# A change to a kernel

A Trainium2 kernel in raw Bass. Each change is traced through the code before it is run; then its result is given, and at the end why.

## The inputs

From the reference program:

~~~python
D_MODEL = 1024
BATCH = 1
SEQ = 256
DEPTH = 2
HEAD_DIM = 64
Q_BLOCK = 128
NSA_HEADS = 8
NSA_KV_HEADS = 2
CMP_LEN = 32
CMP_STRIDE = 16
CMP_HIDDEN = 256
SLC_LEN = 64
SLC_TOPN = 16
NSA_WINDOW = 512
FORCE_SCORE = 1e4
SB_HEADS = 4
SWA_HEADS = 4
SWA_KV_HEADS = 2
SWA_WINDOW = 128
NUM_BUCKETS = 32
MAX_DISTANCE = 128
N_BIAS_HEADS = NSA_HEADS + SWA_HEADS
D_FF = 2816
NORM_EPS = 1e-6
NEG_INF = -1e30
N_BRANCHES = 3
SPLIT_SIZES = (
    NSA_HEADS * HEAD_DIM,
    NSA_KV_HEADS * HEAD_DIM, NSA_KV_HEADS * HEAD_DIM,
    NSA_KV_HEADS * HEAD_DIM, NSA_KV_HEADS * HEAD_DIM,
    NSA_KV_HEADS * HEAD_DIM, NSA_KV_HEADS * HEAD_DIM,
    3 * NSA_HEADS,
    SB_HEADS * HEAD_DIM, SB_HEADS * HEAD_DIM, SB_HEADS * HEAD_DIM,
    SWA_HEADS * HEAD_DIM, SWA_KV_HEADS * HEAD_DIM, SWA_KV_HEADS * HEAD_DIM,
    N_BRANCHES * D_MODEL,
)
D_IN = sum(SPLIT_SIZES)
SPLIT_POINTS = tuple(int(p) for p in np.cumsum(SPLIT_SIZES)[:-1])
GRID_W = 64
CTX_LEN = 256
EPS = 1e-6
def setup_inputs(seed=0):
    out = dict(first_inputs(seed))
    for name, value in second_inputs(seed + 1).items():
        if name != "x":
            out[name + "_2"] = value
    return out
def setup_inputs(seed=0):
    import zlib
    import numpy as np
    out = dict(_drawn_inputs(seed))
    spreads = {}
    factors = {'ffn1_norm': 3.906,
     'mix_norm': 3.49,
     'nsa_q_norm': 8.0,
     'nsa_k_norm': 8.0,
     'swa_q_norm': 8.0,
     'swa_k_norm': 8.0,
     'swa_sinks': 62.592,
     'ffn2_norm': 4.733,
     'norm_mix_g_2': 4.305,
     'norm_mlp_g_2': 25.041,
     'hy_conv_b_2': 4.547,
     'attn_sink_2': 8.0,
     'final_g_2': 20.576,
     'ret_log_rate_2': 27.712,
     'od_w_in_2': 8.0,
     'od_w_out_2': 8.0}
    for name, (base, spread) in spreads.items():
        noise = np.random.default_rng([zlib.crc32(name.encode()), seed]).standard_normal(out[name].shape)
        drawn = base * np.exp(spread * noise) if base else spread * noise
        out[name] = jnp.asarray(drawn.astype(out[name].dtype))
    for name, factor in factors.items():
        out[name] = (out[name] * factor).astype(out[name].dtype)
    return out
~~~

## The kernel

This version passes the check below. Parts that the changes do not touch are left out, as marked.

~~~python
import concourse.bass as bass
from concourse import mybir
from contextlib import ExitStack
import numpy as np
F32 = mybir.dt.float32
F32R = mybir.dt.float32r
ALU = mybir.AluOpType
ACT = mybir.ActivationFunctionType
AX = mybir.AxisListType
NEG = -1e30
EPS = 1e-6
MARKS = []
DEBUG = None
DBG_NC = None
class Queue:
    def __init__(self, sem):
        self.sem, self.items, self.n, self.seen = sem, [], 0, {}
    def wait(self, *after):
        for token in after:
            if isinstance(token, list):
                self.wait(*token)
            elif token is not None and self.seen.get(token[0].name, 0) < token[1]:
                self.seen[token[0].name] = token[1]
                self.items.append((None, token))
    def put(self, instruction, *after):
        self.wait(*after)
        self.items.append((instruction, None))
    def op(self, instruction, *after):
        self.wait(*after)
        self.n += 1
        self.items.append((instruction, (self.sem, 1)))
        return (self.sem, self.n)
    def dma(self, instruction, sem, *after):
        self.wait(*after)
        self.items.append((instruction, (sem[0], 16)))
        sem[1] += 16
        return (sem[0], sem[1])
    def last(self):
        return (self.sem, self.n)
# ... lines 40 to 63 left out
    blk = np.kron(np.eye(2), np.full((64, 64), 1 / 64)).astype(np.float32)
# ... lines 65 to 116 left out
LOW = AHEAD * (2048 + 4096) + 8192
HIGH = 53200 - LOW
def build(nc, t, out):
    ctx = ExitStack()
    with ctx:
        plain, rounded = [], []
        for i, n in enumerate((LOW, HIGH)):
            at = (nc.sbuf_base + 31) // 32 * 32
            plain.append(ctx.enter_context(nc.sbuf_tensor(f"plain{i}", [128, n], F32)))
            rounded.append(nc.alloc_sbuf_tensor_at(f"rounded{i}", [128, n], F32R, offset=at))
        mem = dict(f=plain, r=rounded,
                   banks=[ctx.enter_context(nc.psum_tensor(f"bank{i}", [128, 512], F32)) for i in range(8)],
                   flat=nc.dram_tensor("bias_rows", [12, 128 * 512], F32, kind="Internal"))
        sems = {}
        def sem(name):
            if name not in sems:
                sems[name] = ctx.enter_context(nc.semaphore(name))
            return sems[name]
        order = program(t, out, mem, sem, None)[1]
        queues, _ = program(t, out, mem, sem, order)
        block = ctx.enter_context(nc.Block())
        @block.sync
        def _(eng):
            queues["sp"].run(eng)
        @block.tensor
        def _(eng):
            queues["pe"].run(eng)
        @block.scalar
        def _(eng):
            queues["act"].run(eng)
        @block.vector
        def _(eng):
            queues["dve"].run(eng)
        @block.gpsimd
        def _(eng):
            queues["pool"].run(eng)
def program(t, out, mem, sem, order):
    queues = {n: Queue(sem(f"s_{n}")) for n in ("pe", "act", "dve", "pool", "sp")}
    pe, act, dve, pool, sp = (queues[n] for n in ("pe", "act", "dve", "pool", "sp"))
    MARKS.clear()
    def dump(name, ap, n):
        if DEBUG is not None and order is not None:
# ... lines 159 to 163 left out
            tk = load(d, ap, [sem("dbg_" + name), 0], [q.last() for q in (pe, act, dve, pool)])
            for q in (pe, act, dve, pool, sp):
                q.wait(tk)
    def mark(name):
        MARKS.append((name, sum(1 for x in pe.items if x[0])))
        if DEBUG is not None and order is not None and not name.startswith("  "):
# ... lines 170 to 173 left out
            tk = load(d.rearrange("p (c n) -> p c n", c=8)[:, :, 0:w_], X[:, :, 0:w_], [sem("dbg_" + name), 0], [q.last() for q in (pe, act, dve, pool)])
            for q in (pe, act, dve, pool, sp):
                q.wait(tk)
    banks, flat = mem["banks"], mem["flat"]
# ... lines 178 to 186 left out
    top, END = [LOW], LOW + HIGH
    def take(n):
        a = words(top[0], n)
        top[0] += n
        assert top[0] <= END, top[0]
        return a
# ... lines 193 to 196 left out
    def grid(_t, **kw):
        (k, v), = kw.items()
        return _t.rearrange(f"p ({k} n) -> p {k} n", **{k: v})
    turn = [0]
    freed = [None] * 8
    def bank():
        i = turn[0] % 7
        turn[0] += 1
        return banks[i], i, freed[i]
    slot_sem = [[sem(f"s_raw{i}"), 0] for i in range(AHEAD)]
# ... lines 207 to 209 left out
    def load_raw(m):
# ... lines 211 to 213 left out
        for lo, hi, off, n, k, src in parts:
            dst = raw[lo:hi, off:off + n]
            if callable(k):
                dst = k(dst)
            elif k > 1:
                dst = dst.rearrange("p (k n) -> p k n", k=k)
            units[m] = sp.dma(lambda e, dst=dst, src=src: e.dma_start(dst, src), slot_sem[i], raw_free[i])
    def split_raw(m):
# ... lines 222 to 226 left out
        k1 = a_copy(split_words(o, width), raw, ready, split_free[i])
# ... lines 228 to 230 left out
    def bring_more():
        while order is not None:
            m, n = loaded[0], emitted[0]
            if m < len(order) and (m < AHEAD or (m - AHEAD in done if order[m - AHEAD][2] == "raw" else m - AHEAD < n)):
                load_raw(m)
                loaded[0] += 1
            elif n < m and (n < AHEAD or n - AHEAD in done) and not held[0]:
                split_raw(n)
                emitted[0] += 1
            else:
                return
    def hold():
        held[0] = True
    class Unit:
        def __init__(self, parts, width, kind="split"):
            held[0] = False
            bring_more()
            self.m, self.kind = taken[0], kind
            taken[0] += 1
            plan.append((parts, width, kind))
            self.i = self.m % AHEAD
            if order is not None:
                self.ready = units[self.m]
            else:
                self.ready = None
            self.width = width
            self.raw = words(RAW + 2048 * self.i, width)
# ... lines 258 to 260 left out
        def free(self, token):
# ... lines 262 to 265 left out
            done.add(self.m)
            bring_more()
    def gather(k, *parts, kind="split"):
        cols = sum(p[1] for p in parts)
        lots, at = [], 0
        for src, n in parts:
            lots.append((0, 128, 0, k * cols,
                         lambda d, at=at, n=n: d.rearrange("p (k n) -> p k n", k=k)[:, :, at:at + n],
                         src.rearrange("(k p) n -> p k n", p=128)))
            at += n
# ... lines 276 to 278 left out
    def unit(w, k0, k, c0, n, kind="split"):
        return gather(k, (w[k0 * 128:(k0 + k) * 128, c0:c0 + n], n), kind=kind)
# ... lines 281 to 283 left out
    def fence():
        tokens = [q.last() for q in (pe, act, dve, pool)]
        for q in (pe, act, dve, pool):
            q.wait(tokens)
        return tokens
    def mms(steps, *after):
        pe.wait(*after)
        for s in steps[:-1]:
            pe.put(lambda e, s=s: e.matmul(s[0], s[1], s[2], start=s[3], stop=s[4]), *s[5:])
        s = steps[-1]
        return pe.op(lambda e: e.matmul(s[0], s[1], s[2], start=s[3], stop=s[4]), *s[5:])
    def accumulate(dst, pairs, *after, first=True, last=True):
        n = len(pairs)
        return mms([(dst, p[0], p[1], first and i == 0, last and i == n - 1) + tuple(p[2:])
                    for i, p in enumerate(pairs)], *after)
    def split_sum(dst, pairs, *after, first=True, last=True):
# ... lines 300 to 302 left out
        return accumulate(dst, flat_, *after, first=first, last=last)
    def split_sums(tiles, *after):
        n = len(tiles[0][1])
        pe.wait(*after)
        for i in range(n):
            for dst, pairs in tiles:
                k = split_sum(dst, pairs[i:i + 1], first=i == 0, last=i == n - 1)
        return k
    def transposes(steps, *after):
        pe.wait(*after)
        for o, i in steps[:-1]:
            pe.put(lambda e, o=o, i=i: e.transpose(o, i, ident[0:i.shape[0], 0:i.shape[0]]))
        o, i = steps[-1]
        return pe.op(lambda e: e.transpose(o, i, ident[0:i.shape[0], 0:i.shape[0]]))
    def a_act(o, i, f, *after, bias=0.0, scale=1.0, accum=None):
        if accum is None:
            return act.op(lambda e: e.activation(o, i, f, bias=bias, scale=scale), *after)
        return act.op(lambda e: e.activation(o, i, f, bias=bias, scale=scale, accum_out=accum), *after)
    def a_copy(o, i, *after, scale=1.0):
        return act.op(lambda e: e.activation(o, i, ACT.Copy, scale=scale), *after)
    def tt(q, o, a, b, op, *after):
        return q.op(lambda e: e.tensor_tensor(o, a, b, op), *after)
    def ts(q, o, a, s1, s2, op0, op1, *after):
        if op1 is None:
# ... lines 327 to 330 left out
    def recip(o, a, *after):
        return dve.op(lambda e: e.reciprocal(o, a), *after)
    def d_copy(o, a, *after):
        return dve.op(lambda e: e.tensor_copy(o, a), *after)
    def load(dst, src, s, *after):
        return sp.dma(lambda e: e.dma_start(dst, src), s, *after)
    def split(hi_f, hi, lo, src, *after, q=None):
        k = a_copy(hi, src, *after)
        return [k, tt(q or dve, lo, src, hi_f, ALU.subtract, k, *after)]
    def rsqrt(r, m, tmp, *after):
        k = a_act(r, m, ACT.Sqrt, *after, bias=epsc)
        k = recip(r, r, k)
        k = tt(dve, tmp, r, r, ALU.mult, k, *after)
        k = stt(tmp, m, EPS, tmp, ALU.add, ALU.mult, k)
        k = ts(dve, tmp, tmp, -0.5, 1.5, ALU.mult, ALU.add, k)
        return tt(dve, r, r, tmp, ALU.mult, k)
    base = take(769)
    ident, blk64 = base[:, 0:128], base[:, 128:256]
    strict, valid0 = base[:, 256:384], base[:, 384:385]
    sbmask = base[:, 385:769]
# ... lines 351 to 357 stand in the diff
    adaA, adaB = take_split(160)[1:]
    X = grid(take(4096), c=8)
    rstd, sqs, sqt, ntmp = [None], [None], [None, None], [None, None]
    def scratch(n):
        rstd[0] = take(n)
        sqt[0], sqt[1] = take(n), take(n)
        ntmp[0], ntmp[1] = take(n), take(n)
        sqs[0] = ntmp[0]
        return top[0]
    BASE = top[0]
    PHASE = scratch(256)
    HSf = seen(HS, 8192).rearrange("p (a c n) -> p a c n", a=2, c=8)
    HSr = split_words(HS, 8192).rearrange("p (a c n) -> p a c n", a=2, c=8)
    def hx(k, lo, hi):
        return HSr[:, 0, k, lo:hi], HSr[:, 1, k, lo:hi]
    s_c = [sem("s_const"), 0]
    s_row = [sem("s_rows"), 0]
    s_x = [sem("s_x"), 0]
    s_flat = [[sem(f"s_flat{i}"), 0] for i in range(4)]
# ... lines 377 to 388 stand in the diff
        return a.rearrange("(c p) -> c p", p=128)
    at = 0
    for name, n in (("ffn1_norm", 16), ("mix_norm", 16), ("ffn2_norm", 16), ("norm_mix_g_2", 16),
                    ("norm_mlp_g_2", 16), ("final_g_2", 8), ("hy_conv_b_2", 12), ("hy_bias_2", 4),
                    ("c_2", 8), ("c_ctx_2", 8)):
        a = t[name]
        vec(0, at, name, rows1(a) if len(a.shape) == 1 else rowsof(a), n)
        at += n
    vec(1, 0, "ada_b_2", rowsof(t["ada_b_2"]), 96)
    vec(2, 0, "conv_w", t["hy_conv_w_2"].rearrange("a k (c p) -> (a k c) p", p=128), 36)
    at = 36
    vec(2, at, "cmp_pos", t["nsa_cmp_pos"].rearrange("l (m r) d -> (l m) (r d)", r=2), 32)
    at += 32
    for name in ("nsa_q_norm", "swa_q_norm", "nsa_k_norm", "swa_k_norm", "hy_freq_2", "hy_b1_2", "hy_b2_2"):
# ... lines 403 to 417 stand in the diff
    k4 = pool.op(lambda e: e.memset(epsc, EPS))
    k5 = pool.op(lambda e: e.memset(relx[32:33, :], 1.0), k4)
    pool.op(lambda e: e.memset(onec, 1.0), k5)
    def col(name, i=0, n=1):
        j = place[name] + i
# ... lines 423 to 429 stand in the diff
    ts(dve, nasinks, asinks, -1.0, None, ALU.mult, None)
    ka = a_act(lrate, lrate, ACT.Exp, row_tok)
    ts(dve, lrate, lrate, -1.0, None, ALU.mult, None, ka)
    cc = grid(take(16), c=8)
    ka = a_act(cc[:, :, 0], col("c_2", 0, 8), ACT.Silu, k)
    ka = a_act(cc[:, :, 1], col("c_ctx_2", 0, 8), ACT.Silu)
    zero = take(160)
    kp = pool.op(lambda e: e.memset(zero, 0.0))
    kz = a_copy(adaA, zero, kp)
    kz = a_copy(adaB, zero, kp)
# ... lines 440 to 442 left out
    ka = split(*ch, cc.rearrange("p k a -> p (k a)"), ka)
    chf, clf = (grid(seen(top[0] - 32 + 16 * a, 16), c=8) for a in range(2))
    a_copy(A4[:, :, 0:2], chf, ka, kz)
    a_copy(A4[:, :, 2:4], clf)
    a_copy(B4[:, :, 0:2], chf)
    def turn_in(src, o, *after):
        for tile in range(2):
            for g in range(2):
                b, i, fr = bank()
                k = transposes([(b[:, j * 128:j * 128 + 128], src[:, tile, (4 * g + j) * 128:(4 * g + j + 1) * 128])
# ... lines 453 to 486 stand in the diff
                self.free[c % 2] = self.sum = tt(pool, acc, acc, s, ALU.add, k, self.sum)
            else:
# ... lines 489 to 505 stand in the diff
            st.add(list(after))
        return st
    def rms(st, w, shift=None):
        fence()
        k = st.finish()
        r = rstd[0]
        n = st.hi - st.lo
        res = []
        tf = [None, None]
        for c in range(8):
            tmp = ntmp[c % 2][:, 0:n]
            hi_f, hi, lo = HSf[:, 0, c, 0:n], HSr[:, 0, c, 0:n], HSr[:, 1, c, 0:n]
# ... lines 518 to 521 left out
            if shift is None:
                kk = split(hi_f, hi, lo, tmp, kk, q=pool if c % 2 else dve)
            else:
                ka = [a_act(hi[:, 256 * s:256 * s + 256], tmp[:, 256 * s:256 * s + 256], ACT.Identity, kk[s],
                            bias=shift(c, s)) for s in range(n // 256)]
                kk = ka + [stt(lo[:, 256 * s:256 * s + 256], tmp[:, 256 * s:256 * s + 256], shift(c, s),
                               hi_f[:, 256 * s:256 * s + 256], ALU.add, ALU.subtract, ka[s]) for s in range(n // 256)]
            tf[c % 2] = kk
            res.append(kk)
        sums_done[0] = tf
        return res
    def ffn(l, name, st, filler=None):
        mark(f"{name}{l}")
        wg, wu, wd = (t[f"{name}_w_{n}"][l] for n in ("gate", "up", "down"))
        top[0] = PHASE
        hf, hr, lr = (grid(a, c=22) for a in take_split(22 * 256))
        sg = grid(take(4 * 256), c=4)
        hk = rms(st, lambda c, s: col(f"{name}_norm", l * 8 + c))
        sgf = [None] * 4
        hidk = [None] * 22
        for blk in range(11):
            g, u = unit(wg, 0, 8, blk * 256, 256), unit(wu, 0, 8, blk * 256, 256)
            bs = [bank(), bank()]
            tiles = [(bs[j][0][:, 0:256], [(g.part(k, j * 128), hx(k, 0, 256), hk[k]) for k in range(8)])
                     for j in range(2)]
            if blk == 0:
                k = split_sums(tiles, bs[0][2], bs[1][2], g.ready)
            else:
# ... lines 550 to 555 stand in the diff
                k = split_sum(b[:, 256:512], [(u.part(k, j * 128), hx(k, 0, 256)) for k in range(8)], u.ready)
                s = c % 4
                ka = a_act(sg[:, s, :], b[:, 0:256], ACT.Silu, k, sgf[s])
                freed[i] = kd = tt(dve, sg[:, s, :], sg[:, s, :], b[:, 256:512], ALU.mult, ka)
# ... lines 560 to 566 stand in the diff
            bs = [bank(), bank()]
            for k0, kn in ((0, 8), (8, 8), (16, 6)):
                u = unit(wd, k0, kn, blk * 256, 256)
                for j in range(2):
                    k = split_sum(bs[j][0][:, 0:256],
                                  [(u.part(kk, j * 128), (hr[:, k0 + kk, :], lr[:, k0 + kk, :]), hidk[k0 + kk])
                                   for kk in range(kn)], bs[j][2], u.ready, first=k0 == 0, last=k0 == 16)
                    if k0 == 16:
                        b, i, fr = bs[j]
                        o = blk * 2 + j
                        freed[i] = ko = stt(X[:, o, 0:256], b[:, 0:256], 0.5, X[:, o, 0:256], ALU.mult, ALU.add, k)
                        st.add(ko)
# ... lines 579 to 589 stand in the diff
        tmp = [take(256), take(256)]
        tf = [None, None]
        rest = None
        for blk in range(25):
            todo = rest
            if blk < 24:
                u = unit(t["ada_w_2"][l], 0, 8, blk * 256, 256)
                b, i, fr = bank()
                pairs = []
                for k in range(8):
                    wh, wl = u.part(k, 0, 256)
                    pairs += [(adaA[:, 4 * k:4 * k + 128], wh), (adaB[:, 4 * k:4 * k + 128], wl)]
                k = accumulate(b[:, 0:256], pairs, fr, u.ready)
                ka = a_copy(tmp[blk % 2][0:4, :], b[0:4, 0:256], k, tf[blk % 2])
                u.free(k)
                rest = (blk, b, i, ka)
            if todo is not None:
                n, b, i, k = todo
                s = n % 2
                tf[s] = k = transposes([(b[:, 256 + 4 * j:260 + 4 * j], tmp[s][0:4, j * 128:j * 128 + 128])
                                        for j in range(2)], k)
                v = b[:, 256:264].rearrange("p (j a) -> p j a", j=2)
                o = mods[:, 2 * n:2 * n + 2, :]
                bias = col("ada_b_2", l * 48 + 2 * n, 2).unsqueeze(2).to_broadcast([128, 2, 2])
                k = tt(dve, o, v[:, :, 0:2], bias, ALU.add, k)
                freed[i] = k = tt(dve, o, o, v[:, :, 2:4], ALU.add, k)
            yield
        stt(gm[:, 0:8, :], mods[:, 8:16, :], 1.0,
            col("norm_mix_g_2", l * 8, 8).unsqueeze(2).to_broadcast([128, 8, 2]), ALU.add, ALU.mult, k)
        stt(gm[:, 8:16, :], mods[:, 32:40, :], 1.0,
            col("norm_mlp_g_2", l * 8, 8).unsqueeze(2).to_broadcast([128, 8, 2]), ALU.add, ALU.mult, k)
    def softmax(v, nb, n, sb, st, k, bias, nsink=None, factor=None, ftok=None, bank_i=None):
        nm, rs, es = st[:, 0, 0:nb], st[:, 1, 0:nb], st[:, 2, 0:nb]
        src = v
        if bias is not None:
            k = tt(dve, sb, v, bias, ALU.add, k, ftok)
            freed[bank_i] = k
            src = sb
        k = dve.op(lambda e: e.tensor_reduce(nm, src, AX.X, ALU.max, negate=True), k)
        if nsink is not None:
            k = tt(dve, nm, nm, nsink, ALU.min, k)
        kx = k
        for j in range(nb):
            k = a_act(sb[:, j, :], src[:, j, :], ACT.Exp, kx, bias=nm[:, j:j + 1], accum=rs[:, j:j + 1])
        if bias is None:
            freed[bank_i] = k
        if nsink is not None:
            k2 = tt(dve, es, nm, nsink, ALU.subtract, kx)
            k2 = a_act(es, es, ACT.Exp, k2)
            k = tt(dve, rs, rs, es, ALU.add, k, k2)
        k = recip(rs, rs, k)
        if factor is not None:
# ... lines 642 to 645 left out
    def attend(jobs, fill):
        P = [take(512) for _ in range(2)]
        PT = [take(512) for _ in range(2)]
        ST = [grid(take(16), c=4) for _ in range(2)]
        pf, ptf = [None] * 2, [None] * 2
        out_bank = [None]
        def first(u, s):
            b, i, fr = bank()
            k = mms(u["scores"](b), fr, u.get("after"))
            v = grid(b[:, 0:u["nb"] * u["n"]], c=u["nb"])
            sb = grid(P[s][:, 0:u["nb"] * u["n"]], c=u["nb"])
            dve.wait(pf[s])
            act.wait(pf[s])
            u["pk"] = softmax(v, u["nb"], u["n"], sb, ST[s], k, u["bias"], u.get("nsink"),
                              u.get("factor"), u.get("ftok"), i)
            u["s"] = s
        def second(u):
# ... lines 663 to 667 left out
            freed[i] = u["tk"] = a_copy(PT[s][:, 0:n * 128], b[:, 0:n * 128], k, ptf[s])
        def third(u):
# ... lines 670 to 673 left out
            ptf[s] = k = mms(u["values"](b, PT[s]), u["tk"], fr, u.get("vafter"))
            if u["close"] is not None:
# ... lines 676 to 686 left out
    def mixer(l, st):
        mark(f"mix{l}")
        top[0] = PHASE
# ... lines 690 to 695 left out
        sq, sk = grid(take(512), c=2), grid(take(512), c=2)
# ... lines 697 to 706 left out
        SB = [[take(384) for _ in range(2)] for _ in range(2)]
        sb_at = top[0] - 1536
        top[0] = sb_at
        hn = [take(512), take(512)]
        hnt = take(512)
        MARK = top[0]
# ... lines 713 to 716 left out
        f = [q.last() for q in (pe, act, dve, pool)]
        load(Tn, bass.AP(flat, 127, [[511, 128], [128 * 512, 8], [1, 384]]), s_ph[0], f, flat_tok)
        t_tok = load(Tw, bass.AP(flat, 8 * 128 * 512 + 127, [[511, 128], [128 * 512, 4], [1, 256]]), s_ph[0], f)
# ... lines 720 to 738 left out
        def project(u, js, fr, b, first=True):
# ... lines 740 to 756 left out
        b, i, fr = bank()
# ... lines 758 to 763 left out
        for kv in range(2):
# ... lines 765 to 769 left out
            for g in range(2):
                for par in range(2):
                    lo = par * 64
# ... lines 773 to 780 left out
        b, i, fr = bank()
# ... lines 782 to 795 left out
        b, i, fr = bank()
# ... lines 797 to 816 left out
        b, i, fr = bank()
        k = project(u, (0,), fr, b)
        gT = hn[0][0:24, 0:256]
        freed[i] = gk = a_act(gT, b[0:24, 0:256], ACT.Sigmoid, k, hnf[0])
        u.free(k)
        compress(1, "v", 0)
        b, i, fr = bank()
        k = transposes([(b[:, tile * 24:tile * 24 + 24], gT[:, tile * 128:tile * 128 + 128]) for tile in range(2)], gk, fr)
        freed[i] = hnf[0] = gk = d_copy(gates, grid(b[:, 0:48], c=2), k)
# ... lines 826 to 828 left out
        for dst, c0, x in ((sq, 1304, 0.125), (sk, 1560, 1.0)):
# ... lines 830 to 841 left out
        b, i, fr = bank()
# ... lines 843 to 847 left out
        b, i, fr = bank()
# ... lines 849 to 852 left out
        freed[i] = vck = a_copy(vc[0:15, :, :], grid(b[0:15, 0:128], c=2), k)
# ... lines 854 to 869 left out
        for g in range(2):
            b, i, fr = cb[g]
            steps = []
# ... lines 873 to 880 left out
            for i_ in range(2):
                bias = Tn[:, 4 * g:4 * g + 4, 128 * (1 - i_) + 31:128 * (1 - i_) + 256:16]
# ... lines 883 to 908 left out
        for j in range(4):
            for i_ in range(2):
                for g in range(2):
# ... lines 912 to 928 left out
                    bias = Tn[:, h:h + 1, 0:256] if i_ else Tn[:, h:h + 1, 128:256]
                    jobs.append(dict(scores=scores, values=vals, nb=2, n=n, after=[s1, kk_],
                                     bias=bias.to_broadcast([128, 2, n]), ftok=[gk, t_tok],
                                     factor=gates[:, i_, 8 + h:24:8], vafter=[vk, pctk, vck],
                                     open=g == 0, close=close if g == 1 else None))
        for g in range(2):
            for i_ in range(2):
# ... lines 936 to 951 left out
                lo = 128 * (1 - i_)
                jobs.append(dict(scores=scores, values=vals, nb=2, n=n, after=[s2, wkk],
                                 bias=Tw[:, 2 * g:2 * g + 2, lo:lo + n], ftok=t_tok,
                                 nsink=nsinks[:, 4 * l + 2 * g:4 * l + 2 * g + 2], vafter=[vk],
                                 open=True, close=close))
        def stick():
            sbf = [None] * 2
            for j in range(2):
# ... lines 960 to 968 left out
                for e in range(2):
                    L = SB[e][0]
# ... lines 971 to 987 left out
                for e in range(2):
                    lo, L, h = 64 * e, SB[e][0], 2 * j + e
# ... lines 990 to 995 left out
                yield
        mark("  att")
        top[0] = MARK
        act.wait(pe.last(), dve.last())
        dve.wait(act.last(), pe.last())
        sticks = stick()
        n_fill = [0]
        def fill():
            n_fill[0] += 1
            if n_fill[0] % 2:
                next(gates_left, None)
                if n_fill[0] == 1:
                    compressed_weights()
            elif n_fill[0] > 8:
                next(sticks, None)
        attend(jobs, fill)
        for _ in sticks:
            next(gates_left, None)
        for _ in gates_left:
            pass
        mark("  merge")
        done_ = [q.last() for q in (pe, act, dve)]
        for q in (act, dve, pool):
            q.wait(done_)
        bg4 = bg.rearrange("p (r c) n -> p r c n", r=3)
        sgk = []
        for c in range(4):
            v = bg4[:, :, 2 * c:2 * c + 2, :].rearrange("p r c n -> p r (c n)")
            sgk.append(a_act(v, v, ACT.Sigmoid, bgk[0]))
        dump(f'yh{l}', Yf[:, 0], 2048); dump(f'yl{l}', Yf[:, 1], 2048); dump(f'bg{l}', bg, 6144)
        top[0] = PHASE
        Mf, Mr, Ml = (grid(a, c=8) for a in take_split(2048))
        tmp = [grid(take(768), c=3) for _ in range(2)]
        un, ub, us = t["w_up_nsa"][l], t["w_up_sb"][l], t["w_up_swa"][l]
        mk, tmpf = [], [None, None]
        for blk in range(4):
# ... lines 1032 to 1039 left out
            for j in range(2):
# ... lines 1041 to 1043 left out
                def branch(dst, k0, kn, *after):
                    return split_sum(dst, [(u.part(k, j * 128), (Yr[:, 0, k, :], Yr[:, 1, k, :]))
                                           for k in range(k0, k0 + kn)], u.ready, *after)
# ... lines 1047 to 1055 left out
                k = tt(pool, tm[:, 0, :], tm[:, 0, :], tm[:, 1, :], ALU.add, ka)
                k = tt(pool, tm[:, 0, :], tm[:, 0, :], tm[:, 2, :], ALU.add, k, kb)
                tmpf[o % 2] = k = split(Mf[:, o, :], Mr[:, o, :], Ml[:, o, :], tm[:, 0, :], k)
                mk.append(k)
        st = Stats(0, 256)
        for blk in range(4):
# ... lines 1062 to 1065 left out
            for j in range(2):
# ... lines 1067 to 1072 left out
                freed[i] = ko = tt(dve, X[:, o, 0:256], b[:, 0:256], X[:, o, 0:256], ALU.add, k)
                st.add(ko)
            if blk == 3:
                hold()
# ... lines 1077 to 1081 left out
    def residual(b, k, o, l, which, seqs):
        for s in range(seqs):
            cs = slice(256 * s, 256 * s + 256)
            k2 = stt(X[:, o, cs], b[:, cs], MODS[l][:, 16 + 24 * which + o, s:s + 1], X[:, o, cs],
                     ALU.mult, ALU.add, k)
        return k2
    def mlp(l, st, seqs):
        mark(f"mlp{l}")
        top[0] = PHASE2
# ... lines 1091 to 1096 left out
        st = Stats(0, n)
        hfree = None
        for half in range(seqs):
            hidk = []
            for blk in range(part // 2):
                u = unit(t["mlp_w1_2"][l], 0, 8, (half * part + blk * 2) * 128, 256)
# ... lines 1103 to 1105 left out
                if half + blk == 0:
                    k = split_sums(tiles, bs[0][2], bs[1][2], u.ready)
                for j in range(2):
                    c = blk * 2 + j
                    b, i, fr = bs[j]
                    if half + blk:
                        k = split_sum(*tiles[j], fr, u.ready)
                    r = rt[c % 2]
                    freed[i] = k2 = a_act(r, b[:, 0:n], ACT.Relu, k, rtf[c % 2])
# ... lines 1115 to 1118 left out
            for blk in range(4):
                bs = [bank(), bank()]
                for k0 in range(0, part, 8):
                    u = unit(t["mlp_w2_2"][l], half * part + k0, 8, blk * 256, 256)
                    for j in range(2):
                        b, i, fr = bs[j]
                        k = split_sum(b[:, 0:n], [(u.part(kk, j * 128), (hr[:, k0 + kk, :], lr[:, k0 + kk, :]), hidk[k0 + kk])
                                                  for kk in range(8)], fr, u.ready, first=k0 == 0, last=k0 == part - 8)
                        if k0 == part - 8:
                            freed[i] = ko = residual(b, k, blk * 2 + j, l, 1, seqs)
                            if half == seqs - 1:
                                st.add(ko)
                    if half == seqs - 1 and blk == 3 and k0 == part - 8:
                        hold()
# ... lines 1133 to 1149 stand in the diff
        z = grid(take(2048), c=4)
        Yaf, Yar, Yal = (grid(a, c=4) for a in take_split(2048))
        keep_at = top[0]
        CE = take(128 + 512 + 1024)
        pair, cos2, sin2 = CE[:, 0:128], CE[:, 128:384], CE[:, 384:640]
        wmask = grid(CE[:, 640:1664], c=2)
        f = [q.last() for q in (pe, act, dve, pool)]
        e_tok = load(CE, t["c_even"], s_ph[0], f)
        w = t["ev_w_in_2"][0]
        q = grid(take(2048), c=4)
        kk_ = take(512)
        V = grid(take(512), c=4)
        CU = [take(512) for _ in range(2)]
# ... lines 1163 to 1165 left out
        def rope(j, b, i, k, dst, sc):
            r, tb = CU[j % 2][:, 0:256], CU[j % 2][:, 256:512]
            ka = a_copy(r, b[:, 0:256], k, cuf[j % 2], scale=sc)
            freed[i] = kc_ = a_copy(dst[:, 256:512], b[:, 256:512], k, scale=sc)
            def rest():
                b2, i2, fr2 = bank()
                k = mms([(b2[:, 0:256], pair, r, True, True)], ka, fr2, e_tok)
                freed[i2] = k = tt(dve, tb, b2[:, 0:256], sin2, ALU.mult, k, cuf[j % 2], e_tok)
                k1 = tt(dve, dst[:, 0:256], r, cos2, ALU.mult, ka)
                cuf[j % 2] = k = tt(dve, dst[:, 0:256], dst[:, 0:256], tb, ALU.add, k1, k)
# ... lines 1176 to 1179 left out
        for jj in range(2):
# ... lines 1181 to 1185 left out
            for j in range(2):
# ... lines 1187 to 1189 left out
                if rest is not None:
# ... lines 1191 to 1194 left out
        b, i, fr = bank()
# ... lines 1196 to 1199 left out
        for half in range(2):
            b, i, fr = bank()
            for tile in range(2):
                tok = (half * 2 + tile) * 128
                k = split_sum(b[:, tile * 256:tile * 256 + 256],
                              [(hx(k, tok, tok + 128), u.part(k, 0, 256)) for k in range(8)], fr)
            freed[i] = kk = a_copy(V[:, 2 * half:2 * half + 2, :], grid(b[:, :], c=2)[:, :, 128:256], k)
# ... lines 1207 to 1210 left out
        def convolve():
            for part, blk in ((1, 0), (2, 0), (1, 1), (2, 1), (0, 0), (0, 1)):
                u = unit(w, 0, 8, part * 512 + blk * 256, 256)
                for jj in range(2):
# ... lines 1215 to 1221 left out
                    freed[i] = ka = a_copy(cu, b[:, :], k, cuf[c % 2])
                    k = ts(dve, o, cu, col("conv_w", 12 + c), col("hy_conv_b_2", c), ALU.mult, ALU.add, ka, ck.get("x1", None))
                    o2, cu2 = o.rearrange("p (s n) -> p s n", s=2), cu.rearrange("p (s n) -> p s n", s=2)
                    k = stt(o2[:, :, 1:256], cu2[:, :, 0:255], col("conv_w", c), o2[:, :, 1:256], ALU.mult, ALU.add, k)
                    k = stt(o2[:, :, 0:255], cu2[:, :, 1:256], col("conv_w", 24 + c), o2[:, :, 0:255], ALU.mult, ALU.add, k)
# ... lines 1227 to 1232 left out
                    yield
        def keep(k, c, q0, n, src):
            kk = a_copy(Yar[:, c, q0:q0 + n], src, k)
            return tt(dve, Yal[:, c, q0:q0 + n], src, Yaf[:, c, q0:q0 + n], ALU.subtract, kk)
        jobs = []
        for j in range(4):
            for i_ in range(2):
                for g in range(2):
# ... lines 1241 to 1249 left out
                    jobs.append(dict(scores=scores, values=vals, nb=1, n=512, after=qk,
                                     bias=wmask[:, i_:i_ + 1, :], nsink=nasinks[:, h:h + 1], vafter=vk,
                                     open=g == 0, close=close if g == 1 else None, ftok=e_tok))
        for jj in range(2):
            for i_ in range(2):
                for g in range(2):
# ... lines 1256 to 1266 left out
                    jobs.append(dict(scores=scores, values=vals, nb=2, n=256, after=qk, bias=None,
                                     nsink=nasinks[:, h:h + 2], vafter=vk,
# ... lines 1269 to 1272 left out
        def fill():
            n_fill[0] += 1
            if n_fill[0] % 4 == 1:
                next(conv, None)
        attend(jobs, fill)
        for _ in conv:
            pass
        mark("  filt")
        f = fence()
        top[0] = keep_at
# ... lines 1283 to 1305 left out
        k0 = a_act(dec, dec, ACT.Abs, d_tok)
# ... lines 1307 to 1318 left out
        b, i, fr = bank()
        k = mms([(b[0:64, 0:256], w1[0:33, :], zf[0:33, :], True, True)], fr, d_tok)
        k = sine(hd[0], b, i, "hy_b1_2", k)
        b, i, fr = bank()
# ... lines 1323 to 1338 left out
        b, i, fr = bank()
        k = accumulate(b[:, :], [(ones, Hh[:, a, :]) for a in range(4)], fr, k)
        freed[i] = k = a_act(rn, b[:, :], ACT.Sqrt, k)
# ... lines 1342 to 1385 left out
        st = Stats(0, 512)
        for blk in range(4):
# ... lines 1388 to 1405 left out
    def odd(st):
        mark("odd")
        top[0] = PHASE2
# ... lines 1409 to 1430 left out
        for h in range(4):
            act.wait(pe.last(), dve.last(), pool.last())
            dve.wait(pe.last(), act.last(), pool.last())
            pool.wait(act.last(), dve.last())
# ... lines 1435 to 1438 left out
            for c in range(2):
                b, i, fr = bs[c]
                freed[i] = kb = a_copy(kr[:, c, :], b[:, :], k, scale=1.0 / 16)
# ... lines 1442 to 1447 left out
            freed[i] = ka = a_copy(qr, grid(b[:, :], c=2), k)
            u.free(k)
            rk = []
            for d in range(2):
                co, si = cs_[d]
                for src, dst, n, kk in ((qr, qd[d], 256, ka), (kr, kd[d], 512, kb)):
                    k1 = tt(dve, dst[:, 0, :], src[:, 0, :], co[:, 0:n], ALU.mult, kk, o_tok)
                    k2 = tt(dve, tr[:, 0:n], src[:, 1, :], si[:, 0:n], ALU.mult, dve.last())
                    k1 = tt(dve, dst[:, 0, :], dst[:, 0, :], tr[:, 0:n], ALU.subtract, k1, k2)
                    k2 = tt(dve, dst[:, 1, :], src[:, 1, :], co[:, 0:n], ALU.mult)
                    k1 = tt(dve, tr[:, 0:n], src[:, 0, :], si[:, 0:n], ALU.mult, k1)
                    k1 = tt(dve, dst[:, 1, :], dst[:, 1, :], tr[:, 0:n], ALU.add, k1, k2)
                rk.append(k1)
            vk = []
            for half in range(2):
                u = unit(w, 0, 8, 2048 + h * 512 + half * 256, 256)
                for t2 in range(2):
                    b, i, fr = bank()
                    for tile in range(2):
                        tok = (2 * t2 + tile) * 128
                        k = split_sum(b[:, tile * 256:tile * 256 + 256],
                                      [(hx(k, tok, tok + 128), u.part(k, 0, 256)) for k in range(8)], fr, u.ready)
                    freed[i] = kk = a_copy(V[:, 2 * t2:2 * t2 + 2, half * 256:half * 256 + 256], grid(b[:, :], c=2), k)
# ... lines 1471 to 1473 left out
            def gate_units():
                for d in range(2):
                    for half in range(2):
                        u = unit(w, 0, 8, 4096 + d * 2048 + h * 512 + half * 256, 256)
# ... lines 1478 to 1481 left out
                        freed[i] = kk = a_act(G[d][:, 2 * half:2 * half + 2, :], grid(b[:, :], c=2), ACT.Silu, k)
                        u.free(k)
                        sk[d].append(kk)
                        yield
            gu = gate_units()
            for d in range(2):
                lg = lrate[:, d * 4 + h:d * 4 + h + 1]
                dk = a_act(D, dist[d], ACT.Exp, o_tok, dve.last(), scale=lg)
# ... lines 1490 to 1493 left out
                pvf = pe.last()
# ... lines 1495 to 1511 left out
                next(gu, None)
                ob = []
                for c2 in range(2):
                    b, i, fr = bank()
                    for e_ in range(2):
# ... lines 1517 to 1522 left out
                        k = mms(st_, fr, ak, vk)
                    k2 = a_act(sqb[:, c2 * 2:c2 * 2 + 2, :], grid(b[:, :], c=2), ACT.Square, k, pool.last())
                    ob.append((b, i))
                next(gu, None)
                b, i, fr = bank()
                k = accumulate(b[:, 0:256], [(ones512, sqb[:, c, :]) for c in range(4)], fr, k2)
                freed[i] = kr_ = a_act(rs, b[:, 0:256], ACT.Sqrt, k, dve.last(), bias=epsc)
                kr_ = recip(rs, rs, kr_)
                for c2 in range(2):
                    b, i = ob[c2]
                    o = sqb[:, c2 * 2:c2 * 2 + 2, :]
                    freed[i] = k2 = tt(dve, o, grid(b[:, :], c=2), rs.unsqueeze(1).to_broadcast([128, 2, 256]), ALU.mult, kr_, k)
# ... lines 1535 to 1538 left out
                    else:
                        kp = tt(pool, o, o, g, ALU.mult, k2, sk[d])
                        kp = tt(pool, yv, yv, o, ALU.add, kp)
        mark("  out")
        fence()
# ... lines 1544 to 1548 left out
        st = Stats(0, 256)
        for blk in range(4):
            bs = [bank(), bank()]
            for k0 in range(0, 16, 8):
                u = unit(t["od_w_out_2"][0], k0, 8, blk * 256, 256)
                for j in range(2):
                    b, i, fr = bs[j]
                    k = split_sum(b[:, 0:256], [(u.part(kk, j * 128), (Yr[:, k0 + kk, :], Yl[:, k0 + kk, :]), yk[(k0 + kk) // 2])
                                                for kk in range(8)], fr, u.ready, first=k0 == 0, last=k0 == 8)
                    if k0 == 8:
                        freed[i] = ko = residual(b, k, blk * 2 + j, 1, 0, 1)
                        st.add(ko)
                if blk == 3 and k0 == 8:
                    hold()
                u.free(k)
        return st
    SQT2 = BASE + 512
# ... lines 1566 to 1577 stand in the diff
    mark("final")
    fence()
    k = st.finish()
    top[0] = PHASE2
    O = grid(take(2048), c=2)
    F = grid(take(2048), c=8)
    fk = [stt(F[:, c, :], X[:, c, 0:256], col("final_g_2", c), rstd[0][:, 0:256], ALU.mult, ALU.mult, k) for c in range(8)]
    s_out = [sem("s_out"), 0]
    for tile in range(2):
        ks = []
        for g in range(2):
# ... lines 1589 to 1591 left out
            freed[i] = k = (a_copy if g else d_copy)(O[:, tile, g * 512:g * 512 + 512], b[:, :], k)
            ks.append(k)
        o_tok = load(out[0, tile * 128:tile * 128 + 128, :], O[:, tile, :], s_out, ks)
    sp.wait(o_tok)
    return queues, plan
def kernel(**inputs):
    import numpy as _np
    import concourse.bacc as _bacc
    from concourse import mybir as _mybir
    from concourse.bass_utils import run_bass_kernel_spmd as _run
# ... lines 1602 to 1613 left out
~~~

## The check

Each version is built for the chip and then run in the instruction-level simulator with its race detector on. The run must end, and the outputs must be finite and agree with the reference within bounds. A version can fail by a data race, a semaphore race, a deadlock, NaN or inf, wrong values, a read of memory that it has not written, or a refusal by the build. The simulator fills memory that was never written with NaN and refuses most reads of bytes that still belong to an earlier tile.

## Change 1, to the kernel above

~~~diff
--- before.py
+++ after.py
@@ -351,7 +351,7 @@
     ones, ones1024, ones512 = take(128), take(128), take(128)
     cols = take(360)
     sinks, asinks, lrate = take(8), take(8), take(8)
-    epsc, onec, nsinks, nasinks = take(1), take(1), take(8), take(8)
+    epsc, onec, spare, nsinks, nasinks = take(1), take(1), take(1), take(8), take(8)
     relx = take(12)
     MODS = [grid(take(96), c=48) for _ in range(2)]
     GM = [grid(take(32), c=16) for _ in range(2)]
@@ -377,12 +377,17 @@
     s_ph = [[sem(f"s_phase{i}"), 0] for i in range(2)]
     R = [take(128) for _ in range(3)]
     place = {}
+    def row(dst, src, s):
+        return act.dma(lambda e: e.dma_start(dst, src), s)
+    s_vec = [[sem(f"s_vec{i}"), 0] for i in range(3)]
     def vec(tile, at, name, src, n):
         place[name] = tile * 120 + at
-        return load(R[tile][at:at + n, :], src, s_row)
+        return row(R[tile][at:at + n, :], src, s_vec[tile])
     c_tok = load(base, t["c_base"], s_c)
     xin = grid(take(2048), c=2)
     x_tok = load(xin, t["x"].rearrange("b (c p) d -> p (b c) d", p=128), s_x)
+    hold()
+    bring_more()
     def rowsof(a):
         return a.rearrange("l (c p) -> (l c) p", p=128)
     def rows1(a):
@@ -403,15 +408,21 @@
         place[name] = 240 + at
         n = t[name].shape[0]
         for half in range(2):
-            load(R[2][at:at + n, half * 64:half * 64 + 64], t[name], s_row)
+            row(R[2][at:at + n, half * 64:half * 64 + 64], t[name], s_vec[2])
         at += n
     nrows = [120, 96, at]
-    load(sinks, t["swa_sinks"].rearrange("l h -> (l h)").partition_broadcast(128), s_row)
-    load(asinks, t["attn_sink_2"].rearrange("l h -> (l h)").partition_broadcast(128), s_row)
-    load(lrate, t["ret_log_rate_2"].rearrange("l a h -> (l a h)").partition_broadcast(128), s_row)
-    load(relx[0:32, :], t["rel_bias"], s_row)
+    row(sinks, t["swa_sinks"].rearrange("l h -> (l h)").partition_broadcast(128), s_row)
+    row(asinks, t["attn_sink_2"].rearrange("l h -> (l h)").partition_broadcast(128), s_row)
+    row(lrate, t["ret_log_rate_2"].rearrange("l a h -> (l a h)").partition_broadcast(128), s_row)
+    row(relx[0:32, :], t["rel_bias"], s_row)
+    vec_tok = [(v[0], v[1]) for v in s_vec]
+    setup_end = top[0]
+    top[0] = PHASE + 22 * 512 + 1024 + 512
     onehot = take(1024)
-    row_tok = load(onehot[0:33, :], t["c_onehot"], s_row)
+    relb = [take(128) for _ in range(4)]
+    rrow = [take(512) for _ in range(4)]
+    top[0] = setup_end
+    row_tok = row(onehot[0:33, :], t["c_onehot"], s_row)
     k1 = pool.op(lambda e: e.memset(ones, 1.0))
     k2 = pool.op(lambda e: e.memset(ones1024, 1.0 / 1024))
     k3 = pool.op(lambda e: e.memset(ones512, 1.0 / 512))
@@ -423,7 +434,7 @@
         return cols[:, j:j + n]
     for r in range(3):
         b, i, fr = bank()
-        k = transposes([(b[:, 0:nrows[r]], R[r][0:nrows[r], :])], c_tok, row_tok, fr)
+        k = transposes([(b[:, 0:nrows[r]], R[r][0:nrows[r], :])], c_tok, vec_tok[r], fr)
         freed[i] = k = d_copy(cols[:, r * 120:r * 120 + nrows[r]], b[:, 0:nrows[r]], k)
     k = ts(dve, col("nsa_q_norm", 0, 4), col("nsa_q_norm", 0, 4), 0.125, None, ALU.mult, None, k)
     ts(dve, nsinks, sinks, -1.0, None, ALU.mult, None, row_tok)
@@ -453,34 +464,41 @@
                                 for j in range(4)], fr, *after)
                 dst = X[:, 4 * g:4 * g + 4, o + tile * 128:o + tile * 128 + 128]
                 freed[i] = (a_copy if g else d_copy)(dst, grid(b[:, :], c=4), k)
-    turn_in(xin, 0, c_tok, x_tok)
-    relb = [take(128) for _ in range(4)]
-    rrow = [take(512) for _ in range(4)]
-    rb_free, rr_free = [None] * 4, [None] * 4
-    for h in range(12):
-        lhs = relb[h % 4]
-        k = pool.op(lambda e, lhs=lhs, h=h: e.tensor_copy(lhs[0:33, :], relx[0:33, h:h + 1].to_broadcast([33, 128])),
-                    row_tok, k5, rb_free[h % 4])
-        b, i, fr = bank()
-        half = 0 if h < 8 else 512
-        k = mms([(b[:, :], lhs[0:33, :], onehot[0:33, half:half + 512], True, True)], k, row_tok, fr)
-        rb_free[h % 4] = k
-        freed[i] = k = a_copy(rrow[h % 4], b[:, :], k, rr_free[h % 4])
-        dst = flat[h, :].rearrange("(p n) -> p n", n=512)
-        rr_free[h % 4] = load(dst, rrow[h % 4], s_flat[h % 4], k)
-    flat_tok = list(rr_free)
+                yield
+    for _ in turn_in(xin, 0, c_tok, x_tok):
+        pass
+    flat_tok = [None] * 4
+    def relative():
+        rb_free = [None] * 4
+        for h in range(12):
+            lhs = relb[h % 4]
+            k = pool.op(lambda e, lhs=lhs, h=h: e.tensor_copy(lhs[0:33, :], relx[0:33, h:h + 1].to_broadcast([33, 128])),
+                        row_tok, k5, rb_free[h % 4])
+            b, i, fr = bank()
+            half = 0 if h < 8 else 512
+            k = mms([(b[:, :], lhs[0:33, :], onehot[0:33, half:half + 512], True, True)], k, row_tok, fr)
+            rb_free[h % 4] = k
+            freed[i] = k = a_copy(rrow[h % 4], b[:, :], k, flat_tok[h % 4])
+            dst = flat[h, :].rearrange("(p n) -> p n", n=512)
+            flat_tok[h % 4] = act.dma(lambda e, dst=dst, h=h: e.dma_start(dst, rrow[h % 4]), s_flat[h % 4], k)
+            if h % 4 == 3:
+                yield
+    def chain(*steps):
+        for g in steps:
+            yield from g
     fence()
-    for q in (pe, act, dve, pool):
-        q.wait(flat_tok)
     sums_done = [None]
     class Stats:
-        def __init__(self, lo, hi):
+        def __init__(self, lo, hi, scratch_=None):
             self.lo, self.hi, self.c = lo, hi, 0
+            self.sq, self.acc = scratch_ or ([v[:, 0:hi - lo] for v in sqt], sqs[0][:, 0:hi - lo])
             self.free, self.sum = [None, sums_done[0]], None
         def add(self, token):
-            c, n = self.c, self.hi - self.lo
-            s, acc = sqt[c % 2][:, 0:n], sqs[0][:, 0:n]
+            c = self.c
+            s, acc = self.sq[c % 2], self.acc
             k = a_act(s, X[:, c, self.lo:self.hi], ACT.Square, token, self.free[c % 2])
+            if c == 1:
+                a_act(spare, epsc, ACT.Sqrt)
             if c == 0:
                 self.free[0] = self.sum = pool.op(lambda e: e.tensor_copy(acc, s), k, sums_done[0])
             elif c < 7:
@@ -489,17 +507,37 @@
                 self.k = k
             self.c += 1
         def flush(self):
-            n = self.hi - self.lo
-            b = banks[7][:, 0:n]
-            mms([(b, ones1024, sqs[0][:, 0:n], True, False)], self.sum, freed[7])
-            self.k = mms([(b, ones1024, sqt[1][:, 0:n], False, True)], self.k)
+            b = banks[7][:, self.lo:self.hi]
+            mms([(b, ones1024, self.acc, True, False)], self.sum, freed[7])
+            self.k = mms([(b, ones1024, self.sq[1], False, True)], self.k)
+            return self.k
         def finish(self):
-            self.flush()
-            n = self.hi - self.lo
-            r = rstd[0][:, 0:n]
-            freed[7] = k = a_act(r, banks[7][:, 0:n], ACT.Sqrt, self.k, bias=epsc)
-            sums_done[0] = k = recip(r, r, k)
-            return k
+            return root(self.lo, self.hi, self.flush())
+    def root(lo, hi, *after):
+        r = rstd[0][:, lo:hi]
+        freed[7] = k = a_act(r, banks[7][:, lo:hi], ACT.Sqrt, *after, bias=epsc)
+        sums_done[0] = k = recip(r, r, k)
+        return k
+    class Pair:
+        def __init__(self, a, b):
+            self.a, self.b, self.lo, self.hi = a, b, 0, 512
+        def finish(self):
+            return root(0, 512, self.b.flush(), self.a.flush())
+    class Context:
+        def __init__(self):
+            top[0] = PHASE + 22 * 512 + 1024
+            self.cin = grid(take(2048), c=2)
+            self.st = Stats(256, 512, ([take(256), take(256)], take(256)))
+            f = [q.last() for q in (pe, act, dve, pool)]
+            self.tok = load(self.cin, t["ctx_2"].rearrange("b (c p) d -> p (b c) d", p=128), s_x, f)
+        def steps(self):
+            for _ in range(3):
+                yield
+            yield from turn_in(self.cin, 256, self.tok)
+            k = [act.last(), dve.last()]
+            for c in range(8):
+                self.st.add(k)
+                yield
     def stats_now(lo, hi, *after):
         st = Stats(lo, hi)
         for c in range(8):
@@ -550,6 +588,8 @@
                 for j in range(2):
                     k = split_sum(*tiles[j], bs[j][2], g.ready)
             g.free(k)
+            if filler is not None:
+                next(filler, None)
             for j in range(2):
                 b, i, fr = bs[j]
                 c = blk * 2 + j
@@ -560,7 +600,6 @@
                 sgf[s] = hidk[c] = split(hf[:, c, :], hr[:, c, :], lr[:, c, :], sg[:, s, :], kd)
             u.free(k)
             if filler is not None:
-                next(filler, None)
                 next(filler, None)
         st = Stats(0, 256)
         for blk in range(4):
@@ -579,11 +618,10 @@
                 if blk == 3 and k0 == 16:
                     hold()
                 u.free(k)
-            if filler is not None:
-                next(filler, None)
+                if filler is not None and not (blk == 3 and k0 == 16):
+                    next(filler, None)
         if filler is not None:
-            for _ in filler:
-                pass
+            assert next(filler, None) is None
         return st
     def ada(l):
         mods, gm = MODS[l], GM[l]
@@ -1133,17 +1171,10 @@
                     u.free(k)
             hfree = k
         return st
-    def even():
+    def even(st):
         mark("even")
         top[0] = BASE
-        global_phase = scratch(512)
-        assert global_phase == PHASE2
-        cin = grid(take(2048), c=2)
-        f = fence()
-        x_tok = load(cin, t["ctx_2"].rearrange("b (c p) d -> p (b c) d", p=128), s_x, f)
-        turn_in(cin, 256, x_tok)
-        f = fence()
-        st = stats_now(0, 512)
+        assert scratch(512) == PHASE2
         hk = modnorm(st, 0, 0)
         top[0] = PHASE2
         x0 = grid(take(2048), c=4)
@@ -1566,12 +1597,13 @@
     PHASE2 = BASE + 5 * 512
     st = stats_now(0, 256)
     for l in range(2):
-        top[0] = PHASE + 22 * 512 + 1024
-        st = ffn(l, "ffn1", st, ada(l))
+        st = ffn(l, "ffn1", st, chain(relative(), ada(l)) if l == 0 else ada(l))
+        for q in (pe, act, dve, pool):
+            q.wait(flat_tok)
         st = mixer(l, st)
-        st = ffn(l, "ffn2", st)
-    st.finish()
-    st = even()
+        context = Context() if l == 1 else None
+        st = ffn(l, "ffn2", st, context.steps() if l == 1 else None)
+    st = even(Pair(st, context.st))
     st = mlp(0, st, 2)
     st = odd(st)
     st = mlp(1, st, 1)
~~~

### Trace

1. Hunks in order.
- `spare` is one new word per partition between `onec` and `nsinks`.
- Row loads move from SP to the ACT queue via `row`. The `R` tiles get `s_vec0..2`; the rest keep `s_row`. `hold(); bring_more()` starts raw weight loads early.
- `onehot`, `relb`, `rrow` move to `PHASE + 22*512 + 1024 + 512`; `top[0]` is then restored.
- The `cols` transposes wait on `vec_tok[r]`.
- `turn_in` becomes a generator. The bias-row loop becomes `relative()`, which stores to `flat` on the ACT queue. `flat_tok` becomes a mutable list.
- `Stats` keeps its own scratch and issues a dummy `Sqrt` into `spare`; `flush` writes `banks[7][:, lo:hi]`. `root`, `Pair` and `Context` are new.
- `ffn` calls the filler at new places. `even` takes `st`. The main loop is rewired.

2. Row loads. Does each reader wait for all bytes? `s_vec[2]` collects several DMAs, and `vec_tok` is formed after the last, so it holds the total. PE waits for `vec_tok[r]` before transposing `R[r]`. `s_row` carries sinks, asinks, lrate, relx and onehot: 5 x 16 = 80, and `row_tok` is 80. The Trainium skill's DMA page says only the full count means the data has landed; each wait here is for a full total. Readers of `sinks`, `lrate`, `relx` and `onehot` use `row_tok`, and `asinks` follows on the same DVE queue after that wait. Plain copies from ACT are HWDGE, which is legal.

3. Early `bring_more()`. With `held[0]` true only `load_raw` can run, for `m < AHEAD`. It writes the raw slots, which lie in the low region, and no split is emitted until a `Unit` clears the hold. In the first pass `order is None`, so the call does nothing. Closed.

4. Placement of `onehot`. Setup takes `R` (384), `xin` (2048) and a few hundred words more from `PHASE`, far below `PHASE + 12800`. In `ffn`, `take_split(22*256)` uses 11264 and `sg` 1024, ending at 12288. `ada` takes 512 at its first step, ending at 12800. `onehot` runs 12800..13824, `relb` to 14336, `rrow` to 16384. Nothing in ffn1 overlaps them.

5. `relative()`, h = 0, 4, 11. For h=0 Pool writes `relb[0]` after `row_tok, k5`; PE waits for that; ACT copies to `rrow[0]`; `act.dma(..., k)` waits for ACT's own copy. For h=4, Pool waits on `rb_free[0]` and ACT on `flat_tok[0]` = 16. For h=11 `s_flat3` ends at 48. One DMA per semaphore is in flight at a time. The lambda binds `dst` and `h`. Readers: `load(Tn, ..., f, flat_tok)` comes after the generator has finished (step 6), so its list holds the 48s; the `Tw` load follows on the same SP queue after that wait. Does the mixer overwrite `rrow` while a store still reads it? `q.wait(flat_tok)` on PE, ACT, DVE and Pool precedes `mixer`. Any SP load hidden before `Tn` in the mixer cannot be checked.

6. Are all generators exhausted? Calls per `ffn`: 11 x 2 = 22, plus 4 x 3 − 1 = 11, giving 33. `relative` yields 3, `ada` 25; the chain needs 29 calls to run its final `stt`. `ada(1)` alone needs 26. `Context.steps` yields 3 + 4 + 8 = 15. All fit. `assert next(filler, None) is None` would not detect leftovers, since every yield is `None`, but there are none.

7. Banks under the new filler positions. In the first loop `bs` holds two banks, for instance 0 and 1, while the filler runs. `relative` then takes 2,3,4,5. After the j loop sets `freed[0]`, `freed[1]`, the second call takes 6,0,1,2 with valid tokens. `ada` holds one bank over a yield, and the next call comes after at most two more banks. In the second loop `bs` stays open over two filler calls, which take one bank each: four of seven. No open accumulation bank is reissued.

8. Weight units. At the first filler place `g` is freed and `u` is open; an `ada` unit has index one above `u`. Its `m - AHEAD` is `g` or older for `AHEAD` of at least 2, so it is done. The filler is skipped after the final `hold()`, so no `Unit` undoes it. Every token refers to an instruction already emitted and the queues are filled in trace order, so no wait cycle forms.

9. Dummy `Sqrt`. `epsc` is written by Pool before the setup `fence()`. Can two writes to `spare` on ACT overlap? Between most `Stats`, `rms` fences ACT on its own count. Inside ffn2 there are two: `Context` reaches c=1 on call 9 (blk 4), and the ffn `Stats` reaches it in the down loop. In between, ACT waits for `sgf[s]`, whose list contains ACT tokens from later blocks. Ordered. `k` is not overwritten, so `self.k` stays the Square token.

10. `Context`. `cin` occupies `PHASE + 12288..14336`, the squares and sum 14336..15104; ffn2 ends at 12288. The load waits for the last operation of all four engines; `s_x` goes 16 to 32, with 16 already consumed at setup. PE waits for `self.tok`, and both copies into `X[:, :, 256:512]` wait for PE. `st.add(k)` waits on ACT and DVE after all four copies. These columns are outside what ffn2 uses. The ctx squares go to memory whose mixer users completed before the load.

11. `Pair.finish` and `has_written`. Order: `b.flush()` into columns 256:512, then `a.flush()` into 0:256 of bank 7. By the Trainium skill's PSUM page, `first_mm` clears bits over the whole bank but not data. b's two matmuls are both issued before a's first, so the clear harms no open group; a's second then adds to its own set bits. `root` waits for both and reads 0:512.

12. Scratch change in `even`. `scratch(512)` makes `rstd` `BASE..BASE+512`, over the old `rstd` and old `sqt[0]`. `a` kept its old views at construction: `sq[1]` at +512, `acc` at +768. `root` writes only `BASE..+512`. Are the old squares in `sqt[0]` finished with? Pool's last read at c=6 is `self.sum`, which the flush waits for, and the Sqrt follows the flush. The explicit fences at the start of `even` are gone; `rms` begins with `fence()`. `modnorm`'s body is not printed, so its use of `rms` cannot be read.

13. Space. Persistent growth is one word, 4 bytes. The peak of `top[0]` in the mixer is not printed in full, so no total can be formed.

14. Weighing. No step leaves a printed fault. The riskiest new access is the two-half use of bank 7; it closes on `return root(0, 512, self.b.flush(), self.a.flush())`, which completes one group before the other starts. Residual risk lies in unprinted `modnorm`, mixer and allocation lines. The forecast is a pass.

Verdict before the run: it passes the check (chance of passing: 83 in 100).

### Result

The version passed the check.

## Why change 1 passed

A near version failed with a data race:

~~~text
RaceCondition: Single-core race (core 0)
WRITE(plain1) without proper synchronization with prior op READ(plain1) that updates s_flat1 to 48, but this WRITE only waited on s_flat1 >= 32. The prior op is SDMA packets on HWDGE queue of Activation (qActDynamicHW) engines 0,1,2,3,4,5,6,7,8,9,10,11,12,13,14,15 (#41 on engine 0).
Prior Instruction I-20240 : ACT DMACopy wait:S[s_act]>=49 out=[dt.float32@bias_rows_set+589824:[[512, 128], [1, 512]]] in=[dt.float32@plain1_set+22368:[[26576, 128], [1, 512]]] queue=qActDynamicHW mode=Copy oob_is_err=True cce_op=AluOpType.bypass single_packet=False ant_dge_precooked=True  update:S[s_flat1]+=16
[cut]
~~~

From that version to this one:

~~~diff
--- before.py
+++ after.py
@@ -1599,4 +1599,6 @@
     for l in range(2):
         st = ffn(l, "ffn1", st, chain(relative(), ada(l)) if l == 0 else ada(l))
+        for q in (pe, act, dve, pool):
+            q.wait(flat_tok)
         st = mixer(l, st)
         context = Context() if l == 1 else None
~~~

The easiest place to break was moving the bias rows into ffn1. `relative()` stores `rrow[h % 4]` with `act.dma(..., s_flat[h % 4], k)`, and the last round of stores is waited for by no later `a_copy`. The mixer then sets `top[0] = PHASE` and hands the same words out again. The lines that keep it right are `for q in (pe, act, dve, pool):` and `q.wait(flat_tok)` ahead of `mixer(l, st)`; by then every entry of `flat_tok` is 48.

The near version differs only by lacking them. Its message names a store into `bias_rows` at 589824 = 9 x 65536, so h = 9: the third store on `s_flat1`, raising it to 48. The conflicting write had waited only for 32. That is the value the `a_copy` for h = 9 waits for before refilling `rrow[1]`. The late writer is not named; it is likely a mixer write reusing those words, ordered behind ACT.

The old setup had the same wait straight after the loop. The deciding rule comes from the code and the message: a buffer that a DMA reads may be rewritten once the writer is ordered after the semaphore total of its last reading DMA; a wait for an earlier total on that semaphore does not cover that last read. The Trainium skill's DMA page agrees that only the full count shows completion.

On a chip. No chip run of this version is shown, and a pass in the simulator leaves that open.

The trace in hindsight. The forecast was right. Step 5 decided it: it asked whether the mixer overwrites `rrow` during a store and closed on `q.wait(flat_tok)`, the very lines the near version lacks. Its end value, 48 after three stores, matches the message. Step 14 nevertheless ranked bank 7 as riskiest.

Step 8 assumed `AHEAD` of at least 2, a line left out; the printed row length 26576 equals `53200 - LOW`, so `LOW` is 26624 and `AHEAD` is 3, which confirms it. Steps 5, 12 and 13 left doubts on unprinted mixer, `modnorm` and allocation lines; the pass settles these for the simulator only.

To carry over. When a loop that stores SBUF buffers by DMA is moved later, check that the wait for each buffer's last store moves with it and stands before the next phase reuses those words; the loop's own reuse waits cover only the earlier stores.
